# A change to a kernel

A Trainium2 kernel in Tile. Each change is traced through the code before it is run; then its result is given, and at the end why.

## The inputs

From the reference program:

~~~python
D_MODEL = 1024
BATCH = 1
SEQ = 2048
DEPTH = 2
CHUNK = 64
TM_HEAD = 64
TM_WIDTH = D_MODEL // 2
TM_HEADS = TM_WIDTH // TM_HEAD
TM_DECAY_RANK = 64
TM_AICL_RANK = 64
TM_LN_EPS = 64e-5
SC_WIDTH = D_MODEL // 2
SC_KERNEL = 3
CF_WIDTH = D_MODEL // 2
CF_KERNEL = 31
SSD_HEAD = 64
SSD_WIDTH = D_MODEL // 2
SSD_HEADS = SSD_WIDTH // SSD_HEAD
SSD_STATE = 128
SSD_GROUPS = 2
SSD_HPG = SSD_HEADS // SSD_GROUPS
SSD_CONV = 4
SSD_XBC = SSD_WIDTH + 2 * SSD_GROUPS * SSD_STATE
TM_COLS = 4 * TM_WIDTH + TM_DECAY_RANK + TM_AICL_RANK
SC_COLS = 4 * SC_WIDTH
EVEN_COLS = TM_COLS + SC_COLS
CF_COLS = 3 * CF_WIDTH
SSD_COLS = SSD_WIDTH + SSD_XBC + SSD_HEADS
ODD_COLS = CF_COLS + SSD_COLS
NORM_EPS = 1e-6
kernel_name = "hybrid_rwkv7_shortconv_conformer_ssd_trunk"
_first_inputs = setup_inputs
_narrow_inputs = setup_inputs
~~~

The reference program's inputs, by name, type and shape:

~~~text
x: float32 [1, 2048, 1024]
c: float32 [1, 1024]
ada_w: float32 [2, 1024, 3072]
ada_b: float32 [2, 3072]
norm_pre: float32 [2, 1024]
norm_post: float32 [2, 1024]
ev_w_in: float32 [1, 1024, 4224]
ev_w_out: float32 [1, 1024, 1024]
tm_mu: float32 [1, 2176]
tm_w0: float32 [1, 512]
tm_w2: float32 [1, 64, 512]
tm_a0: float32 [1, 512]
tm_a2: float32 [1, 64, 512]
tm_k_k: float32 [1, 8, 64]
tm_k_a: float32 [1, 8, 64]
tm_r_k: float32 [1, 8, 64]
tm_lnx_g: float32 [1, 512]
tm_lnx_b: float32 [1, 512]
sc_conv_w: float32 [1, 3, 512]
od_w_in: float32 [1, 1024, 3080]
od_w_out: float32 [1, 1024, 1024]
cf_conv_w: float32 [1, 31, 512]
cf_conv_b: float32 [1, 512]
cf_ln_g: float32 [1, 512]
cf_ln_b: float32 [1, 512]
ssd_conv_w: float32 [1, 4, 1024]
ssd_conv_b: float32 [1, 1024]
ssd_dt_bias: float32 [1, 8]
ssd_a_log: float32 [1, 8]
ssd_d: float32 [1, 8]
ssd_norm_g: float32 [1, 512]
~~~

## The kernel

This version passes the check below. Parts that the changes do not touch are left out, as marked.

~~~python
from contextlib import ExitStack
import numpy as np
import concourse.bass as bass
import concourse.tile as tile
from concourse import mybir
from concourse._compat import with_exitstack
F32 = mybir.dt.float32
F32R = mybir.dt.float32r
BF16 = mybir.dt.bfloat16
AF = mybir.ActivationFunctionType
ALU = mybir.AluOpType
AX = mybir.AxisListType
PSUM = bass.MemoryType.PSUM
DRAM = bass.MemoryType.DRAM
P = 128
D = 1024
KT = D // P
HALF = 1024
BL = 512
CH = 64
# ... lines 21 to 27 stand in the diff
_OFF = {}
_n = 0
for _name, _w in _COLS:
    _OFF[_name] = (_n, _n + _w)
    _n += _w
NCOL = _n
_CONST = [("ident", 128), ("maskbd", 128), ("onesbd", 128), ("tri", 128), ("parity", 2), ("xinit", 512)]
# ... lines 35 to 40 left out
def host_constants():
    c = np.zeros((P, NCONST + 512), np.float32)
    i = np.arange(P)
    c[:, slice(*_COFF["ident"])] = np.eye(P)
    s, t = i[:, None] % CH, np.arange(CH)[None, :]
    c[:, slice(*_COFF["maskbd"])] = np.concatenate([s < t, s <= t], 1)
    c[:, slice(*_COFF["onesbd"])] = i[:, None] // CH == i[None, :] // CH
    c[:, slice(*_COFF["tri"])] = i[:, None] <= i[None, :]
    dup = (i % 32) // 16
    c[:, slice(*_COFF["parity"])] = dup[:, None] == np.arange(2)[None, :]
    x = np.zeros((P, 16, 32), np.float32)
    for j in range(16):
        x[i, j, 2 * j + dup] = 1.0
    c[:, slice(*_COFF["xinit"])] = x.reshape(P, 512)
    return c
class Job:
    def __init__(self, load, evac, pre=None, mm=None):
        self.load, self.evac, self.pre, self.mm = load, evac, pre, mm
class Trunk:
# ... lines 60 to 89 stand in the diff
    def cst(self, name):
        lo, hi = _COFF[name]
        return self.cc[:, lo:hi]
    def setup(self):
        nc, I = self.nc, self.I
        self.cp = self.const.tile([P, NCOL], F32, name="cp")
        nc.sync.dma_start(out=self.cp, in_=I["cols"])
# ... lines 97 to 103 stand in the diff
            n[0] += w
            return d[:, n[0] - w:n[0]]
        V = nc.vector
        self.omu = take(17)
        V.tensor_scalar(out=self.omu, in0=self.col("mu"), scalar1=-1.0, scalar2=1.0, op0=ALU.mult, op1=ALU.add)
        self.hw0, self.ha0 = take(4), take(4)
        V.tensor_scalar(out=self.hw0, in0=self.col("w0"), scalar1=0.5, scalar2=None, op0=ALU.mult)
        V.tensor_scalar(out=self.ha0, in0=self.col("a0"), scalar1=0.5, scalar2=None, op0=ALU.mult)
        self.hka, self.omhka = take(4), take(4)
        V.tensor_scalar(out=self.hka, in0=self.col("k_a"), scalar1=0.5, scalar2=None, op0=ALU.mult)
        V.tensor_scalar(out=self.omhka, in0=self.col("k_a"), scalar1=-0.5, scalar2=1.0, op0=ALU.mult, op1=ALU.add)
        self.nkk = take(4)
        V.tensor_scalar(out=self.nkk, in0=self.col("k_k"), scalar1=-1.0, scalar2=None, op0=ALU.mult)
        self.lnxg8 = take(4)
        V.tensor_scalar(out=self.lnxg8, in0=self.col("lnx_g"), scalar1=8.0, scalar2=None, op0=ALU.mult)
        self.hsdb = take(8)
        V.tensor_scalar(out=self.hsdb, in0=self.col("sd_b"), scalar1=0.5, scalar2=None, op0=ALU.mult)
        self.hcfg, self.hcflb = take(4), take(4)
        V.tensor_scalar(out=self.hcfg, in0=self.col("cf_g"), scalar1=0.5, scalar2=None, op0=ALU.mult)
        V.tensor_scalar(out=self.hcflb, in0=self.col("cf_lb"), scalar1=0.5, scalar2=None, op0=ALU.mult)
        self.carry = self.const.tile([P, 17 + 8], F32, name="carry")
        V.memset(self.carry, 0.0)
        self.ones = self.const.tile([P, P], F32, name="ones")
# ... lines 127 to 163 stand in the diff
        for hb in range(2):
            ps = self.tr.tile([P, BL], F32, name="tr")
# ... lines 166 to 174 stand in the diff
        self.nc.scalar.copy(out=hi, in_=raw)
        (eng or self.nc.gpsimd).tensor_tensor(out=lo, in0=raw, in1=hi.bitcast(F32), op=ALU.subtract)
    def load_w(self, src, eng=None):
        r = self.raw(src)
        w = []
        for z in range(2):
            t = self.wp.tile([P, 2, BL], F32R, name="w")
            self.split(t[:, 0], t[:, 1], r[:, z * BL:(z + 1) * BL], eng)
            w.append(t)
        return lambda i, k: w[k // 4][:, i, (k % 4) * P:(k % 4 + 1) * P]
    def proj(self, ps, w, a):
        n = 0
        for k in range(KT):
            for i, j in ((0, 0), (0, 1), (1, 0)):
                self.nc.tensor.matmul(ps, lhsT=w(i, k), rhs=a[:, j, k * BL:(k + 1) * BL],
                                      start=(k == 0 and i + j == 0), stop=(k == KT - 1 and i == 1))
# ... lines 191 to 292 stand in the diff
        p = self.st
        self.SC = p.tile([P, 16, 2, P], F32, name="SC")
        self.AR = p.tile([P, 16, P], F32, name="AR")
        self.BKT = p.tile([P, 16, 2, CH], F32, name="BKT")
        self.UV = p.tile([P, 16, 2, CH], F32, name="UV")
        self.scal = p.tile([P, 16, 2], F32, name="scal")
# ... lines 299 to 309 left out
    def mixed(self, ps, ti, tag, bufs=1):
        nc = self.nc
        q = self.t.tile([P, BL + 1], F32, name="q", bufs=2)
        nc.scalar.activation(out=q[:, 1:BL + 1], in_=ps, func=AF.Copy, scale=self.col("mu", ti, ti + 1))
        nc.gpsimd.tensor_copy(q[:, 0:1], self.carry[:, ti:ti + 1])
        nc.gpsimd.tensor_copy(self.carry[:, ti:ti + 1], q[:, BL:BL + 1])
# ... lines 316 to 322 stand in the diff
        def evac_wda(bl, ps):
            self.wda[bl] = self.mixed(ps, 16, "wda", 2)
            A.activation(out=self.wda[bl][0:64], in_=self.wda[bl][0:64], func=AF.Tanh)
        jobs = [Job(W(16), evac_wda)]
# ... lines 327 to 333 stand in the diff
        t = self.t
        mult, add = ALU.mult, ALU.add
        R = (slice(0, 64), slice(64, 128))
        mask = self.cst("maskbd")
        pc = slice(p, p + 1)
        c3 = lambda ap: ap.rearrange("p (c t) -> p c t", t=CH)
        Pt, PI, E, kf, BK, bv, sg = ([None, None] for _ in range(7))
        cs = [slice(0, 8), slice(8, 16)]
        w2 = [None]
        def decay(bl):
            if bl == 0:
                w2[0] = t.tile([P, P], F32, name="w2a2")
                nc.sync.dma_start(out=w2[0], in_=self.I["w2a2"][:, p * P:(p + 1) * P])
            ps = self.tr.tile([P, BL], F32, name="tr")
            TE.matmul(ps, lhsT=w2[0][R[0]], rhs=self.wda[bl][R[0]], start=True, stop=True)
            lw = t.tile([P, BL], F32, name="tA")
            A.activation(out=lw, in_=ps, func=AF.Tanh, scale=0.5, bias=self.hw0[:, pc])
            V.tensor_scalar(out=lw, in0=lw, scalar1=-DECAY, scalar2=-DECAY, op0=mult, op1=add)
            V.tensor_tensor_scan(out=lw, data0=self.reset, data1=lw, initial=0.0, op0=mult, op1=add)
            ps = self.tr.tile([P, BL], F32, name="tr")
            TE.matmul(ps, lhsT=w2[0][R[1]], rhs=self.wda[bl][R[1]], start=True, stop=True)
            th = t.tile([P, BL], F32, name="tD", bufs=2)
            A.activation(out=th, in_=ps, func=AF.Tanh, scale=0.5, bias=self.ha0[:, pc])
            pt = t.tile([P, 8, CH + 1], F32, name="tP", bufs=2)
# ... lines 358 to 360 left out
            A.activation(out=pi, in_=lw, func=AF.Exp, scale=-1.0)
# ... lines 362 to 365 left out
        def evac_k(bl, ps):
            while self.chain_done < (bl + 1) * 8:
                self.tick()
# ... lines 369 to 373 left out
            bk = BK[bl] = t.tile([P, 8, P], F32, name="BK", bufs=2)
# ... lines 375 to 379 left out
            self.bg.append(norm(bl, kap))
        def norm(bl, kap):
            ps = self.tr.tile([P, 4, 2, CH], F32, name="tr")
            for q in range(4):
                TE.transpose(out=ps[:, q].rearrange("p r n -> p (r n)"), in_=kap[:, q * P:(q + 1) * P], identity=self.ident)
            yield
            sq = t.tile([P, 4, 2, CH], F32, name="tA")
            A.activation(out=sq, in_=ps, func=AF.Square)
            ss = self.small.tile([P, 4, 2], F32, name="kss")
            V.tensor_reduce(out=ss, in_=sq, axis=AX.X, op=add)
            V.tensor_scalar(out=ss, in0=ss, scalar1=1e-24, scalar2=None, op0=ALU.max)
            V.reciprocal(out=ss, in_=ss)
            for r in range(2):
                for par in range(2):
                    V.tensor_scalar(out=self.scal[R[1 - r], bl * 8 + par:bl * 8 + 8:2, r], in0=ss[R[par], :, r],
                                    scalar1=-0.5, scalar2=None, op0=mult)
            yield
        def evac_r(bl, ps):
            rm = self.mixed(ps, p, "tG", 2)
            V.tensor_tensor(out=self.AR[:, cs[bl], CH:P], in0=c3(rm), in1=Pt[bl][:, :, 1:CH + 1], op=mult)
            V.scalar_tensor_tensor(out=kf[bl], in0=rm, scalar=self.col("r_k", p, p + 1), in1=kf[bl], op0=mult, op1=mult)
            self.bg.append(scores(bl))
        def scores(bl):
            for c4 in range(2):
                pss = []
                for r in range(2):
                    ps = self.tr.tile([P, 4, P], F32, name="tr")
                    pss.append(ps)
                for c in range(4):
                    for r in range(2):
                        TE.matmul(pss[r][:, c], lhsT=BK[bl][R[r], c4 * 4 + c], rhs=self.AR[R[r], bl * 8 + c4 * 4 + c], start=True, stop=True)
# ... lines 411 to 417 left out
            pss = []
            for r in range(2):
                ps = self.tr.tile([P, 8, CH], F32, name="tr")
# ... lines 421 to 436 left out
            ps = self.tr.tile([P, BL], F32, name="tr")
# ... lines 438 to 441 left out
            ps = self.tr.tile([P, 4, 2, CH], F32, name="tr")
# ... lines 443 to 451 left out
            th = t.tile([P, BL], F32, name="tA")
# ... lines 453 to 457 left out
        for bl in range(2):
# ... lines 459 to 463 left out
    def inverse(self):
        nc = self.nc
        V, A, TE = nc.vector, nc.scalar, nc.tensor
# ... lines 467 to 469 left out
        mult, add = ALU.mult, ALU.add
        TT = t.tile([P, 32, 32], F32, name="BK", bufs=2)
        quad = [(1 - q // 2, q % 2, slice(q * 32, q * 32 + 32)) for q in range(4)]
        for hd, blk, rows in quad:
            src = SC[rows, :, hd, blk * 32:blk * 32 + 32].rearrange("p c t -> p t c").unsqueeze(2).broadcast_to([32, 32, 2, 16])
# ... lines 475 to 489 left out
        XF = t.tile([P, 32, 16, 2], F32, name="BK", bufs=2)
        V.tensor_tensor(out=XF, in0=X.rearrange("p j t -> p t j").unsqueeze(3).broadcast_to([P, 32, 16, 2]),
                        in1=self.cst("parity").unsqueeze(1).unsqueeze(1).broadcast_to([P, 32, 16, 2]), op=mult)
        XT = t.tile([P, 32, 2, 16], F32, name="BK", bufs=2)
        V.transpose(out=XT, in_=XF)
# ... lines 495 to 500 left out
        ps = self.tr.tile([P, 16, 32], F32, name="tr")
# ... lines 502 to 507 left out
        ps = self.tr.tile([P, 16, 32], F32, name="tr")
# ... lines 509 to 514 left out
    def wkv_chunk(self, p, c, yp):
        nc = self.nc
        V, A, G, TE = nc.vector, nc.scalar, nc.gpsimd, nc.tensor
        SC, AR, UV, BKT = self.SC, self.AR, self.UV, self.BKT
# ... lines 519 to 523 left out
        zp = self.ch.tile([P, CH], F32, name="ch")
# ... lines 525 to 530 left out
        up = self.ch.tile([P, CH], F32, name="ch")
# ... lines 532 to 537 left out
        sps = self.ch.tile([P, CH], F32, name="ch")
# ... lines 539 to 541 left out
        V.scalar_tensor_tensor(out=sn, in0=sps, scalar=PL, in1=sp, op0=ALU.mult, op1=ALU.add)
# ... lines 543 to 549 left out
    def wkv_out(self, h, p, bl, yp, bv, sg):
        nc = self.nc
        V, A, G, TE = nc.vector, nc.scalar, nc.gpsimd, nc.tensor
        add, mult = ALU.add, ALU.mult
# ... lines 554 to 556 left out
        m = self.small.tile([P, 8], F32, name="ym")
        V.tensor_reduce(out=m, in_=y, axis=AX.X, op=add)
        V.tensor_scalar(out=m, in0=m, scalar1=1.0 / CH, scalar2=None, op0=mult)
        V.tensor_tensor(out=y, in0=y, in1=m.unsqueeze(2).broadcast_to([P, 8, CH]), op=ALU.subtract)
        yield
        sq = self.t.tile([P, 8, CH], F32, name="tA")
        A.activation(out=sq, in_=y, func=AF.Square)
        v = self.small.tile([P, 8], F32, name="yv")
        V.tensor_reduce(out=v, in_=sq, axis=AX.X, op=add)
# ... lines 566 to 569 left out
        V.tensor_tensor(out=y, in0=y, in1=v.unsqueeze(2).broadcast_to([P, 8, CH]), op=mult)
        yield
        ps = self.tr.tile([P, BL], F32, name="tr")
        for q in range(4):
            TE.transpose(out=ps[:, q * P:(q + 1) * P], in_=y[:, 2 * q:2 * q + 2].rearrange("p a n -> p (a n)"), identity=self.ident)
        yield
        o = self.t.tile([P, BL], F32, name="yo", bufs=2)
        A.activation(out=o, in_=ps, func=AF.Identity, scale=self.lnxg8[:, p:p + 1], bias=self.col("lnx_b", p, p + 1))
        V.tensor_tensor(out=o, in0=o, in1=bv[bl], op=add)
        V.scalar_tensor_tensor(out=o, in0=o, scalar=0.5, in1=sg[bl], op0=mult, op1=mult)
# ... lines 580 to 583 left out
    def shortconv_jobs(self, h, g, W):
        nc = self.nc
        V, A, G = nc.vector, nc.scalar, nc.gpsimd
        add, mult = ALU.add, ALU.mult
        t = self.t
        hs, us = [None, None], [None, None]
        w = self.col("sc_w")
# ... lines 591 to 605 left out
        def evac_g(bl, ps):
            th = t.tile([P, BL], F32, name="tA")
            A.activation(out=th, in_=ps, func=AF.Tanh, scale=0.5)
# ... lines 609 to 612 left out
    def odd_setup(self):
        nc = self.nc
        V = nc.vector
        p = self.st
        mult = ALU.mult
        self.cfw = p.tile([P, 124], F32, name="cfw")
        V.tensor_scalar(out=self.cfw, in0=self.col("cf_w"), scalar1=0.5, scalar2=None, op0=mult)
        self.sdw = p.tile([P, 40], F32, name="sdw")
        V.tensor_scalar(out=self.sdw, in0=self.cp[:, _OFF["sd_w"][0]:_OFF["sd_b"][1]], scalar1=0.5, scalar2=None, op0=mult)
        self.na = p.tile([P, 8], F32, name="na")
        nc.scalar.activation(out=self.na, in_=self.col("a_log"), func=AF.Exp)
        V.tensor_scalar(out=self.na, in0=self.na, scalar1=-1.0, scalar2=None, op0=mult)
        self.ccf = p.tile([P, 4, 30], F32, name="ccf")
        V.memset(self.ccf, 0.0)
        self.csd = p.tile([P, 8, 3], F32, name="csd")
        V.memset(self.csd, 0.0)
# ... lines 629 to 635 stand in the diff
        jobs = [Job(self.load_dt, lambda bl, ps: self.evac_dt(b, st, ps), mm=self.mm_dt)]
        for g in range(2):
            jobs.append(Job(W(20 + g), lambda bl, ps, g=g: self.evac_xbc(4 + g, st, ps)))
        for g in range(2):
            jobs.append(Job(W(22 + g), lambda bl, ps, g=g: self.evac_xbc(6 + g, st, ps)))
        for j in range(4):
            jobs.append(Job(W(16 + j), lambda bl, ps, j=j: self.evac_xbc(j, st, ps)))
        for j in range(4):
            jobs.append(Job(W(12 + j), lambda bl, ps, j=j: self.evac_gate(st["sz"], j, ps, "sz")))
        cf = []
        for j in range(4):
            cf.append(Job(W(4 + j), lambda bl, ps, j=j: self.evac_glu(st, j, ps)))
            cf.append(Job(W(j), lambda bl, ps, j=j: self.evac_val(st, j, ps)))
        cg = [Job(W(8 + j), lambda bl, ps, j=j: self.evac_gate(st["cg"], j, ps, "cg")) for j in range(4)]
        def last(bl, ps, f=jobs[-1].evac):
            f(bl, ps)
            for q in range(4):
                self.bg.append(self.ssd_chunk(b, q, st))
        jobs[-1].evac = last
        def last(bl, ps, f=cg[-1].evac):
            f(bl, ps)
            self.bg.append(self.conf_out(b, st))
        cg[-1].evac = last
        return jobs + cf + cg
    def evac_gate(self, out, j, ps, tag):
        out[j] = th = self.t.tile([P, BL], F32, name=tag, bufs=4)
        self.nc.scalar.activation(out=th, in_=ps, func=AF.Tanh, scale=0.5)
        self.nc.vector.scalar_tensor_tensor(out=th, in0=th, scalar=1.0, in1=ps, op0=ALU.add, op1=ALU.mult)
    def evac_glu(self, st, g, ps):
        st["th"] = self.t.tile([P, BL], F32, name="tA")
        self.nc.scalar.activation(out=st["th"], in_=ps, func=AF.Tanh, scale=0.5)
    def evac_val(self, st, g, ps):
        nc = self.nc
        V, G = nc.vector, nc.gpsimd
        u = self.t.tile([P, BL + 30], F32, name="u", bufs=2)
        G.tensor_copy(u[:, 0:30], self.ccf[:, g])
        V.scalar_tensor_tensor(out=u[:, 30:BL + 30], in0=st["th"], scalar=1.0, in1=ps, op0=ALU.add, op1=ALU.mult)
        G.tensor_copy(self.ccf[:, g], u[:, BL:BL + 30])
        self.bg.append(self.conv31(st, g, u))
    def conv31(self, st, g, u):
        nc = self.nc
        V, A, G = nc.vector, nc.scalar, nc.gpsimd
        add, mult = ALU.add, ALU.mult
        w = lambda j: self.cfw[:, 4 * j + g:4 * j + g + 1]
        acc = st["co"][g] = self.t.tile([P, BL], F32, name="co", bufs=4)
        side = self.t.tile([P, BL], F32, name="cs")
        A.activation(out=acc, in_=u[:, 0:BL], func=AF.Identity, scale=w(0), bias=self.col("cf_b", g, g + 1))
        A.mul(out=side, in_=u[:, 1:BL + 1], mul=w(1))
        pool = list(range(2, 2 + POOL_TAPS))
        dve = list(range(2 + POOL_TAPS, 31))
        while dve:
# ... lines 687 to 689 left out
            if pool:
                j = pool.pop(0)
                pr = self.t.tile([P, BL], F32, name="pr", bufs=2)
                A.mul(out=pr, in_=u[:, j:j + BL], mul=w(j))
                G.tensor_tensor(out=side, in0=pr, in1=side, op=add)
            yield
        assert not pool
        V.tensor_tensor(out=acc, in0=acc, in1=side, op=add)
        yield
    def conf_out(self, b, st):
        nc = self.nc
        V, A, G, TE = nc.vector, nc.scalar, nc.gpsimd, nc.tensor
        add, mult = ALU.add, ALU.mult
# ... lines 703 to 705 left out
        for q in range(4):
            ps = self.tr.tile([P, BL], F32, name="tr")
            for g in range(4):
                TE.transpose(out=ps[:, g * P:(g + 1) * P], in_=co[g][:, q * P:(q + 1) * P], identity=self.ident)
            yield
            sts = self.small.tile([P, 6], F32, name="bst")
# ... lines 712 to 722 left out
            ps = self.tr.tile([P, BL], F32, name="tr")
# ... lines 724 to 726 left out
            w = t.tile([P, BL], F32, name="yo", bufs=2)
# ... lines 728 to 738 left out
        V, A, G = nc.vector, nc.scalar, nc.gpsimd
        add, mult = ALU.add, ALU.mult
# ... lines 741 to 752 left out
        V.scalar_tensor_tensor(out=acc, in0=th, scalar=1.0, in1=acc, op0=add, op1=mult)
# ... lines 754 to 760 left out
        ps = self.tr.tile([P, 4, P], F32, name="tr")
# ... lines 762 to 782 left out
    def evac_dt(self, b, st, ps):
        raw = self.t.tile([16, BL], F32, name="tA")
        self.nc.scalar.copy(out=raw, in_=ps[0:16])
        self.bg.insert(0, self.ssd_dt(b, st, raw))
    def ssd_dt(self, b, st, raw):
        nc = self.nc
        V, A, G, TE = nc.vector, nc.scalar, nc.gpsimd, nc.tensor
        add, mult = ALU.add, ALU.mult
        t = self.t
        ps = self.tr.tile([P, 4, 16], F32, name="tr")
# ... lines 793 to 799 left out
        V.tensor_tensor(out=z, in0=r[:, :, 0:8], in1=r[:, :, 8:16], op=add)
        V.tensor_tensor(out=z, in0=z, in1=self.col("dt_b").unsqueeze(1).broadcast_to([P, 4, 8]), op=add)
        V.scalar_tensor_tensor(out=u, in0=z, scalar=-1.0, in1=z, op0=mult, op1=ALU.max)
        A.activation(out=u, in_=u, func=AF.Exp, scale=-1.0)
        yield
        V.tensor_scalar(out=s, in0=u, scalar1=2.0, scalar2=None, op0=add)
        V.reciprocal(out=s, in_=s)
        V.tensor_tensor(out=u, in0=u, in1=s, op=mult)
        V.tensor_tensor(out=s, in0=u, in1=u, op=mult)
        V.tensor_scalar(out=h, in0=s, scalar1=1.0 / 17, scalar2=None, op0=mult)
# ... lines 810 to 812 left out
        V.scalar_tensor_tensor(out=h, in0=h, scalar=1.0, in1=u, op0=add, op1=mult)
        V.tensor_scalar(out=z, in0=z, scalar1=0.0, scalar2=None, op0=ALU.max)
        V.scalar_tensor_tensor(out=dt, in0=h, scalar=2.0, in1=z, op0=mult, op1=add)
        V.tensor_tensor(out=da, in0=dt, in1=self.na.unsqueeze(1).broadcast_to([P, 4, 8]), op=mult)
        yield
        ps = self.tr.tile([P, 4, 8], F32, name="tr")
        TE.matmul(ps, lhsT=self.cst("tri"), rhs=da, start=True, stop=True)
# ... lines 820 to 822 left out
        ps = self.tr.tile([32, P], F32, name="tr")
        TE.transpose(out=ps, in_=acs.rearrange("p c h -> p (c h)"), identity=self.ident)
        at = t.tile([32, P], F32, name="at")
# ... lines 826 to 832 left out
    def ssd_chunk(self, b, q, st):
        nc = self.nc
        V, A, G, TE = nc.vector, nc.scalar, nc.gpsimd, nc.tensor
        add, mult, sub = ALU.add, ALU.mult, ALU.subtract
        t = self.t
        dt, acs, el, ad, B, C, sz = (st[n] for n in ("dt", "acs", "el", "ad", "B", "C", "sz"))
        ts = slice(q * P, (q + 1) * P)
        hb = lambda ap, n=CH: ap.unsqueeze(2).broadcast_to([P, 8, n])
# ... lines 841 to 843 left out
        nc.sync.dma_start(out=rep, in_=ad[q * 8:(q + 1) * 8].unsqueeze(0).broadcast_to([P, 8, P]))
        ps = self.tr.tile([P, 4, P], F32, name="tr")
        for g in range(2):
            TE.matmul(ps[:, g], lhsT=B[g][:, ts], rhs=C[g][:, ts], start=True, stop=True)
            TE.transpose(out=ps[:, 2 + g], in_=B[g][:, ts], identity=self.ident)
        yield
        cb = t.tile([P, 2, P], F32, name="cb")
        V.tensor_tensor(out=cb, in0=ps[:, 0:2], in1=self.cst("tri").unsqueeze(1).broadcast_to([P, 2, P]), op=mult)
        BT = t.tile([P, 2, P], F32, name="BT")
        A.copy(out=BT, in_=ps[:, 2:4])
        cd = self.small.tile([P, 8], F32, name="cd")
        A.activation(out=cd, in_=rep[:, :, P - 1], func=AF.Exp)
        de = self.small.tile([P, 8], F32, name="de")
        V.tensor_tensor(out=de, in0=rep[:, :, P - 1], in1=acs[:, q], op=sub)
        A.activation(out=de, in_=de, func=AF.Exp)
        xd = t.tile([P, BL], F32, name="xd")
        V.tensor_tensor(out=h3(xd), in0=x, in1=hb(dt[:, q]), op=mult)
        yield
        xw = t.tile([P, BL], F32, name="xw")
        V.tensor_tensor(out=h3(xw), in0=h3(xd), in1=hb(de), op=mult)
# ... lines 864 to 868 left out
        for g in range(2):
            V.tensor_tensor(out=rep[:, 4 * g:4 * g + 4], in0=rep[:, 4 * g:4 * g + 4],
                            in1=cb[:, g:g + 1].broadcast_to([P, 4, P]), op=mult)
        yield
        sps = self.ch.tile([P, BL], F32, name="ch")
        for g in range(2):
            TE.matmul(sps[:, g * 256:(g + 1) * 256], lhsT=BT[:, g], rhs=xw[:, g * 256:(g + 1) * 256], start=True, stop=True)
        yo = self.yps.tile([P, BL], F32, name="yp")
        for g in range(2):
            TE.matmul(yo[:, g * 256:(g + 1) * 256], lhsT=C[g][:, ts], rhs=self.S[:, g * 256:(g + 1) * 256], start=True, stop=True)
# ... lines 879 to 883 left out
        V.tensor_tensor(out=h3(sn), in0=h3(self.S), in1=hb(cd), op=mult)
        V.tensor_tensor(out=sn, in0=sn, in1=sps, op=add)
        self.S = sn
        y = t.tile([P, BL], F32, name="sy")
        V.tensor_tensor(out=h3(y), in0=h3(yo), in1=hb(el[:, q]), op=mult)
        yield
        V.tensor_tensor(out=h3(xw), in0=x, in1=hb(self.col("sd_d")), op=mult)
        V.tensor_tensor(out=y, in0=y, in1=xw, op=add)
        V.tensor_tensor(out=y, in0=y, in1=yd, op=add)
        ps = self.tr.tile([P, BL], F32, name="tr")
        for j in range(4):
            TE.transpose(out=ps[:, j * P:(j + 1) * P], in_=sz[j][:, ts], identity=self.ident)
        yield
        V.tensor_tensor(out=y, in0=y, in1=ps, op=mult)
        sq = t.tile([P, BL], F32, name="th", bufs=2)
        ss = self.small.tile([P, 1], F32, name="ss")
        A.activation(out=sq, in_=y, func=AF.Square, accum_out=ss)
        self.rstd(ss, SSDW, 4e-6)
        yield
        yield
        V.tensor_scalar(out=y, in0=y, scalar1=ss, scalar2=None, op0=mult)
        yield
        ps = self.tr.tile([P, 4, P], F32, name="tr")
        for j in range(4):
            TE.transpose(out=ps[:, j], in_=y[:, j * P:(j + 1) * P], identity=self.ident)
        yield
        o = t.tile([P, 4, P], F32, name="yo", bufs=2)
        V.tensor_tensor(out=o, in0=ps, in1=self.col("sd_ng").unsqueeze(2).broadcast_to([P, 4, P]), op=mult)
        nc.sync.dma_start(out=self.y[1][b][:, 4:8, ts], in_=o)
        yield
SSDW = 512
POOL_TAPS = 9
def tile_trunk(ctx, tc, I, out, T):
# ... lines 917 to 964 stand in the diff
        "sd_b": col(a["ssd_conv_b"]), "sd_ng": col(a["ssd_norm_g"]), "dt_b": rep(a["ssd_dt_bias"]), "a_log": rep(a["ssd_a_log"]),
        "sd_d": rep(a["ssd_d"]),
    }
    f["cols"] = np.concatenate([parts[n] for n, _ in _COLS], 1)
    f["consts"] = host_constants()
    return {n: np.ascontiguousarray(v, dtype=np.float32) if v.dtype == np.float32 else v for n, v in f.items()}
def kernel(**inputs):
    import concourse.bacc as bacc
    from concourse.bass_utils import run_bass_kernel_spmd
    T = inputs["x"].shape[1]
    nc = bacc.Bacc("TRN2", target_bir_lowering=False, num_devices=1)
    arrays, I = {}, {}
    for n, v in lay_out(inputs).items():
        arrays[f"in_{n}_dram"] = v
        I[n] = nc.dram_tensor(f"in_{n}_dram", v.shape, mybir.dt.from_np(v.dtype), kind="ExternalInput").ap()
    out = nc.dram_tensor("out_0_dram", (T, D), F32, kind="ExternalOutput").ap()
    with tile.TileContext(nc) as tc, ExitStack() as ctx:
        tile_trunk(ctx, tc, I, out, T)
    r = run_bass_kernel_spmd(nc, [arrays], core_ids=[0])
    return r.results[0]["out_0_dram"].reshape(1, T, D)
~~~

## The check

Each version is built for the chip and then run in the instruction-level simulator with its race detector on. The run must end, and the outputs must be finite and agree with the reference within bounds. A version can fail by a data race, a semaphore race, a deadlock, NaN or inf, wrong values, a read of memory that it has not written, or a refusal by the build. The simulator fills memory that was never written with NaN and refuses most reads of bytes that still belong to an earlier tile. Tile gives a tile its slot at its first write; tiles of one tag take their slots in the order in which the code first writes them, while other ready work may be reordered; a deadlock over slots is found when the kernel is built. The race detector takes semaphore waits and drains, with what follows from them, as order. Queue order serves between TensorE's matmuls and transposes, except in the row-tile case below; on another engine it does not order a compute instruction's write after an earlier compute instruction's read, whatever the distance. It also counts as data races, when nothing orders them, two engines on one PSUM bank and 32-partition quadrant, reads included; two matmuls from different row tiles of one tiling mode into one bank and quadrant; and two Pool instructions in which different Q7 cores both read or both write the same 16 partitions, the cores being counted from each operand's start partition. A wait on an engine's compute instruction covers its earlier compute instructions. Most reads of SBUF or PSUM bytes last written under another tensor's name are refused, padding included.

## Change 1, to the kernel above

~~~diff
--- before.py
+++ after.py
@@ -21,7 +21,7 @@
 TM_TILES = 17
 DECAY = 0.5 * float(np.exp(-0.5))
 _COLS = [
-    ("ada_b", 48), ("norm_pre", 16), ("norm_post", 16), ("mu", 17), ("w0", 4), ("a0", 4), ("k_k", 4),
+    ("c", 8), ("ada_b", 48), ("norm_pre", 16), ("norm_post", 16), ("mu", 17), ("w0", 4), ("a0", 4), ("k_k", 4),
     ("k_a", 4), ("r_k", 4), ("lnx_g", 4), ("lnx_b", 4), ("sc_w", 12), ("cf_w", 124), ("cf_b", 4),
     ("cf_g", 4), ("cf_lb", 4), ("sd_w", 32), ("sd_b", 8), ("sd_ng", 4), ("dt_b", 8), ("a_log", 8), ("sd_d", 8),
 ]
@@ -60,30 +60,45 @@
     def __init__(self, ctx, tc, I, out, T, dbg=None):
         self.ctx, self.tc, self.nc, self.I, self.out, self.T = ctx, tc, tc.nc, I, out, T
         self.NH = T // HALF
-        self.bg = []
+        self.bg, self.urgent, self.slow = [], [], []
+        self.held = False
+        self.h, self.wo = {}, {}
         nc = self.nc
         pool = lambda n, b, **k: ctx.enter_context(tc.tile_pool(name=n, bufs=b, **k))
         self.const = pool("const", 1)
         self.act = pool("act", 2)
         self.wp = pool("wp", 4)
-        self.xp = pool("xp", 4)
+        self.xp = pool("xp", 2)
         self.small = pool("small", 3)
         self.pp = pool("pp", 3, space=PSUM)
         self.tr = pool("tr", 2, space=PSUM)
         self.ch = pool("ch", 1, space=PSUM)
         self.yps = pool("yps", 2, space=PSUM)
         self.dram = pool("dram", 1, space=DRAM)
-    def tick(self, n=1):
-        for _ in range(n):
-            if not self.bg:
-                return
+    def step(self, queue):
+        held = False
+        if queue:
             try:
-                next(self.bg[0])
+                held = next(queue[0])
             except StopIteration:
-                self.bg.pop(0)
-    def drain(self, gen=None):
-        while self.bg and (gen is None or gen in self.bg):
-            self.tick()
+                queue.pop(0)
+        return held
+    def side(self):
+        if self.urgent and not self.held:
+            self.step(self.urgent)
+        else:
+            self.held = self.step(self.slow)
+    def tick(self):
+        self.step(self.bg)
+        self.side()
+    def drain(self, *queues):
+        for queue in queues:
+            while queue:
+                self.step(queue)
+    def ready(self, made, key):
+        while key not in made:
+            self.side()
+        return made[key]
     def col(self, name, a=0, b=None):
         lo, hi = _OFF[name]
         return self.cp[:, lo + a:(hi if b is None else lo + b)]
@@ -97,7 +112,7 @@
         self.cc = self.const.tile([P, NCONST], F32, name="cc")
         nc.scalar.dma_start(out=self.cc, in_=I["consts"][:, :NCONST])
         self.ident = self.cst("ident")
-        d = self.const.tile([P, 80], F32, name="derived")
+        d = self.const.tile([P, 88], F32, name="derived")
         self.derived = d
         n = [0]
         def take(w):
@@ -127,37 +142,42 @@
         V.memset(self.ones, 1.0)
         self.nhalf = self.const.tile([P, 8], F32, name="nhalf")
         V.memset(self.nhalf, -0.5)
-        self.ada, self.gp = {}, {}
+        self.gp = {}
+        self.cact = take(8)
+        nc.scalar.activation(out=self.cact, in_=self.col("c"), func=AF.Tanh, scale=0.5)
+        V.scalar_tensor_tensor(out=self.cact, in0=self.cact, scalar=1.0, in1=self.col("c"), op0=ALU.add, op1=ALU.mult)
+        V.tensor_scalar(out=self.cact, in0=self.cact, scalar1=0.5, scalar2=None, op0=ALU.mult)
+        self.mod = [self.const.tile([P, 24], F32, name=f"mod{l}") for l in range(2)]
+        self.gs = [self.const.tile([P, 16], F32, name=f"gs{l}") for l in range(2)]
         self.yready = [0, 0]
         NBLK = self.T // BL
         self.y = [[self.dram.tile([P, KT, BL], F32, name=f"y{l}_{b}") for b in range(NBLK)] for l in range(2)]
         self.x1 = [self.dram.tile([P, D], F32, name=f"x1_{t}") for t in range(self.T // P)]
-    def modulation(self, l):
-        nc, I = self.nc, self.I
+    def mod_tile(self, l, j, r):
+        nc = self.nc
+        ps = self.ch.tile([P, 1], F32, name="ch")
+        for k in range(KT):
+            nc.tensor.matmul(ps, lhsT=r[:, k * P:(k + 1) * P], rhs=self.cact[:, k:k + 1], start=k == 0, stop=k == KT - 1)
+        m = self.mod[l][:, j:j + 1]
+        nc.vector.tensor_tensor(out=m, in0=ps, in1=self.col("ada_b", 24 * l + j, 24 * l + j + 1), op=ALU.add)
+        if 8 <= j < 16:
+            nc.vector.scalar_tensor_tensor(out=self.gs[l][:, j - 8:j - 7], in0=m, scalar=1.0,
+                                           in1=self.col("norm_pre", 8 * l + j - 8, 8 * l + j - 7), op0=ALU.add, op1=ALU.mult)
+        if j >= 16:
+            nc.vector.tensor_tensor(out=self.gs[l][:, j - 8:j - 7], in0=m, in1=self.col("norm_post", 8 * l + j - 16, 8 * l + j - 15),
+                                    op=ALU.mult)
+    def modulation(self, l, tiles, spread):
+        for j in tiles:
+            r = self.raw(self.I["ada_w"][l, j], "h")
+            for _ in range(spread):
+                yield True
+            self.mod_tile(l, j, r)
+            yield
+    def gate_row(self, l):
+        nc = self.nc
         V = nc.vector
-        crow = self.xp.tile([P, D], F32, name="x")
-        nc.sync.dma_start(out=crow, in_=I["c"][0:1, :].broadcast_to([P, D]))
-        cact = self.xp.tile([P, D], F32, name="x")
-        nc.scalar.activation(out=cact, in_=crow, func=AF.Tanh, scale=0.5)
-        V.scalar_tensor_tensor(out=cact, in0=cact, scalar=1.0, in1=crow, op0=ALU.add, op1=ALU.mult)
-        mod = self.const.tile([P, 24], F32, name=f"mod{l}")
-        for j in range(24):
-            at = self.xp.tile([P, D], F32, name="x") if l or j % 2 else self.t.tile([P, D], F32, name="BK", bufs=2)
-            nc.sync.dma_start(out=at, in_=I["ada_w"][l, j])
-            V.scalar_tensor_tensor(out=at, in0=at, scalar=0.5, in1=cact, op0=ALU.mult, op1=ALU.mult, accum_out=mod[:, j:j + 1])
-            yield
-        V.tensor_tensor(out=mod, in0=mod, in1=self.col("ada_b", 24 * l, 24 * l + 24), op=ALU.add)
-        shift = mod[:, 0:8]
-        gs = self.const.tile([P, 16], F32, name=f"gs{l}")
-        V.scalar_tensor_tensor(out=gs[:, 0:8], in0=mod[:, 8:16], scalar=1.0, in1=self.col("norm_pre", 8 * l, 8 * l + 8),
-                               op0=ALU.add, op1=ALU.mult)
-        V.tensor_tensor(out=gs[:, 8:16], in0=mod[:, 16:24], in1=self.col("norm_post", 8 * l, 8 * l + 8), op=ALU.mult)
-        self.ada[l] = (gs, shift)
-    def gate_row(self, l):
-        nc = self.nc
-        V = nc.vector
-        gs = self.ada[l][0]
-        dg = self.xp.tile([P, 8, P], F32, name="x")
+        gs = self.gs[l]
+        dg = self.xp.tile([P, 8, P], F32, name="h")
         V.tensor_tensor(out=dg, in0=self.ident.unsqueeze(1).broadcast_to([P, 8, P]),
                         in1=gs[:, 8:16].unsqueeze(2).broadcast_to([P, 8, P]), op=ALU.mult)
         gp = self.const.tile([P, D], F32, name="gp")
@@ -166,9 +186,10 @@
             for q in range(4):
                 nc.tensor.matmul(ps[:, q * P:(q + 1) * P], lhsT=self.ones, rhs=dg[:, hb * 4 + q], start=True, stop=True)
             V.tensor_copy(gp[:, hb * BL:(hb + 1) * BL], ps)
-        return gp
-    def raw(self, src):
-        r = self.xp.tile([P, D], F32, name="x")
+            yield True
+        self.gp[l] = gp
+    def raw(self, src, tag="x"):
+        r = self.xp.tile([P, D], F32, name=tag)
         self.nc.sync.dma_start(out=r if len(src.shape) == 2 else r.rearrange("p (k t) -> p k t", k=src.shape[1]), in_=src)
         return r
     def split(self, hi, lo, raw, eng=None):
@@ -191,102 +212,156 @@
                 n += 1
                 if n % 4 == 0:
                     self.tick()
-    def run_jobs(self, jobs, acts):
-        nxt = jobs[0].load()
-        for n, job in enumerate(jobs):
-            w, nxt = nxt, None
-            for bl, a in enumerate(acts):
-                if job.pre:
-                    job.pre(bl)
-                ps = self.pp.tile([P, BL], F32, name="pp")
-                if bl == 0 and n + 1 < len(jobs):
-                    nxt = jobs[n + 1].load()
-                (job.mm or self.proj)(ps, w, a)
-                job.evac(bl, ps)
-    def hblock(self, l, b):
-        nc = self.nc
-        gs, shift = self.ada[l]
+    def run_jobs(self, jobs, acts, freed):
+        N, B = len(jobs), len(acts)
+        if B == 1:
+            order = [(n, 0) for n in range(N)]
+        else:
+            order = [(n, bl) for m in range(2, N - 2) for n, bl in ((m, 0), (m, 1))]
+            pair = lambda n: [(n, 0), (n + 1, 0), (n, 1), (n + 1, 1)]
+            order = pair(0) + order + pair(N - 2)
+        w, todo, uses, left = {}, list(range(N)), [B] * N, [N] * B
+        for n, bl in order:
+            job = jobs[n]
+            if n not in w:
+                w[n] = jobs[todo.pop(0)].load()
+            a = self.ready(self.h, acts[bl])
+            if job.pre:
+                job.pre(bl)
+            ps = self.pp.tile([P, BL], F32, name="pp")
+            if todo and len(w) < 2:
+                w[todo[0]] = jobs[todo.pop(0)].load()
+            (job.mm or self.proj)(ps, w[n], a)
+            uses[n] -= 1
+            if not uses[n]:
+                del w[n]
+            left[bl] -= 1
+            if not left[bl]:
+                freed(bl)
+            job.evac(bl, ps)
+    def norm_rows(self, x):
+        nc = self.nc
+        ss = self.small.tile([P, 1], F32, name="ss")
+        ss2 = self.small.tile([P, 2], F32, name="ss2")
+        sq = self.t.tile([P, BL], F32, name="tA")
+        for z in range(2):
+            nc.scalar.activation(out=sq, in_=x[:, z * BL:(z + 1) * BL], func=AF.Square, accum_out=ss2[:, z:z + 1])
+        nc.vector.tensor_tensor(out=ss, in0=ss2[:, 0:1], in1=ss2[:, 1:2], op=ALU.add)
+        self.rstd(ss, D, 1e-6)
+        nc.vector.tensor_scalar(out=x, in0=x, scalar1=ss, scalar2=None, op0=ALU.mult)
+    def to_columns(self, l, a, xs, d0, nd, off):
+        nc = self.nc
+        n = len(xs) * P
+        ps = self.tr.tile([P, BL], F32, name="tr")
+        for dd in range(nd):
+            for q, x in enumerate(xs):
+                nc.tensor.transpose(out=ps[:, dd * n + q * P:dd * n + (q + 1) * P], in_=x[:, (d0 + dd) * P:(d0 + dd + 1) * P],
+                                    identity=self.ident)
+        for dd in range(nd):
+            d = d0 + dd
+            tmp = self.t.tile([P, n], F32, name="yo", bufs=2)
+            nc.scalar.activation(out=tmp, in_=ps[:, dd * n:(dd + 1) * n], func=AF.Identity,
+                                 scale=self.gs[l][:, d:d + 1], bias=self.mod[l][:, d:d + 1])
+            o = slice(d * BL + off, d * BL + off + n)
+            nc.vector.tensor_copy(a[:, 0, o], tmp)
+            nc.vector.tensor_tensor(out=a[:, 1, o], in0=tmp, in1=a.bitcast(F32)[:, 0, o], op=ALU.subtract)
+    def x_rows(self, l, t, x):
+        self.nc.sync.dma_start(out=x, in_=self.I["x"][t * P:(t + 1) * P] if l == 0 else self.x1[t])
+        return x
+    def hblock(self, l, b, spread=1):
+        a = None
+        for half in range(2):
+            xs = [self.x_rows(l, b * 4 + half * 2 + q, self.xp.tile([P, D], F32, name="h")) for q in range(2)]
+            yield True
+            for x in xs:
+                self.norm_rows(x)
+            for _ in range(spread):
+                yield True
+            if a is None:
+                a = self.act.tile([P, 2, KT * BL], F32R, name="act")
+            for g in range(4):
+                self.to_columns(l, a, xs, 2 * g, 2, half * 256)
+                for _ in range(spread):
+                    yield True
+        self.h[l, b] = a
+    def first_block(self):
+        xs = [self.x_rows(0, t, self.t.tile([P, D], F32, name="x0", bufs=4)) for t in range(4)]
+        r = {}
+        for d in range(KT):
+            for j in (8 + d, d):
+                r[j] = self.t.tile([P, D], F32, name="ada", bufs=16)
+                self.nc.sync.dma_start(out=r[j], in_=self.I["ada_w"][0, j])
+        for x in xs:
+            self.norm_rows(x)
         a = self.act.tile([P, 2, KT * BL], F32R, name="act")
-        for half in range(2):
-            xs = []
-            for q in range(2):
-                t = b * 4 + half * 2 + q
-                x = self.xp.tile([P, D], F32, name="x")
-                nc.sync.dma_start(out=x, in_=self.I["x"][t * P:(t + 1) * P] if l == 0 else self.x1[t])
-                ss = self.small.tile([P, 1], F32, name="ss")
-                sq = self.t.tile([P, BL], F32, name="tA")
-                ss2 = self.small.tile([P, 2], F32, name="ss2")
-                for z in range(2):
-                    nc.scalar.activation(out=sq, in_=x[:, z * BL:(z + 1) * BL], func=AF.Square, accum_out=ss2[:, z:z + 1])
-                nc.vector.tensor_tensor(out=ss, in0=ss2[:, 0:1], in1=ss2[:, 1:2], op=ALU.add)
-                self.rstd(ss, D, 1e-6)
-                nc.vector.tensor_scalar(out=x, in0=x, scalar1=ss, scalar2=None, op0=ALU.mult)
-                xs.append(x)
-            for g in range(4):
-                ps = self.tr.tile([P, BL], F32, name="tr")
-                for dd in range(2):
-                    for q in range(2):
-                        nc.tensor.transpose(out=ps[:, dd * 256 + q * P:dd * 256 + (q + 1) * P],
-                                            in_=xs[q][:, (2 * g + dd) * P:(2 * g + dd + 1) * P], identity=self.ident)
-                for dd in range(2):
-                    d = 2 * g + dd
-                    tmp = self.t.tile([P, 256], F32, name="yo", bufs=2)
-                    nc.scalar.activation(out=tmp, in_=ps[:, dd * 256:(dd + 1) * 256], func=AF.Identity,
-                                         scale=gs[:, d:d + 1], bias=shift[:, d:d + 1])
-                    o = d * BL + half * 256
-                    nc.vector.tensor_copy(a[:, 0, o:o + 256], tmp)
-                    nc.vector.tensor_tensor(out=a[:, 1, o:o + 256], in0=tmp, in1=a.bitcast(F32)[:, 0, o:o + 256], op=ALU.subtract)
-        return a
+        for d in range(KT):
+            for j in (8 + d, d):
+                self.mod_tile(0, j, r[j])
+            self.to_columns(0, a, xs, d, 1, 0)
+        self.h[0, 0] = a
     def rstd(self, ss, n, eps):
         nc = self.nc
         nc.gpsimd.tensor_scalar(out=ss, in0=ss, scalar1=1.0 / n, scalar2=eps, op0=ALU.mult, op1=ALU.add)
         nc.gpsimd.tensor_tensor(out=ss, in0=ss, in1=self.nhalf[:, 0:1], op=ALU.pow)
-    def out_proj(self, l, tiles):
-        nc, I = self.nc, self.I
+    def w_out(self, l, dh, spread=0):
+        w = self.act.tile([P, 2, KT * BL], F32R, name="act")
+        for k in range(0, KT, 2):
+            s = slice(k * BL, (k + 2) * BL)
+            r = self.raw(self.I["w_out"][l, dh][:, s], "h")
+            for _ in range(spread):
+                yield True
+            self.split(w[:, 0, s], w[:, 1, s], r, self.nc.vector)
+            self.wo[l, dh] = w
+            for kk in (k, k + 1):
+                self.wo[l, dh, kk] = w
+            yield
+    def out_proj(self, l, order, freed):
+        nc = self.nc
         V = nc.vector
-        if l not in self.gp:
-            self.gp[l] = self.gate_row(l)
-        gp = self.gp[l]
-        ws = []
-        for dh in range(2):
-            w = self.act.tile([P, 2, KT * BL], F32R, name="act")
-            for k in range(0, KT, 2):
-                s = slice(k * BL, (k + 2) * BL)
-                self.split(w[:, 0, s], w[:, 1, s], self.raw(I["w_out"][l, dh][:, s]), V)
-            ws.append(w)
-        tiles = list(tiles)
-        def load(t):
+        gp = self.ready(self.gp, l)
+        tiles = list(range(self.T // P))
+        y, pss, uses = {}, {}, [0, 0]
+        def load():
+            t = tiles.pop(0)
             while self.yready[l] <= t:
                 self.tick()
             b, o = t // 4, (t % 4) * P
-            return self.load_w(self.y[l][b][:, :, o:o + P])
-        nxt = load(tiles[0])
-        for t in tiles:
-            y = nxt
-            x = self.xp.tile([P, D], F32, name="x")
-            nc.sync.dma_start(out=x, in_=I["x"][t * P:(t + 1) * P] if l == 0 else self.x1[t])
-            pss = []
-            ss2 = self.small.tile([P, 2], F32, name="ss2")
-            for dh in range(2):
-                if dh == 1 and t != tiles[-1]:
-                    nxt = load(t + 1)
-                ps = self.pp.tile([P, BL], F32, name="pp")
-                for k in range(KT):
-                    for i, j in ((0, 0), (0, 1), (1, 0)):
-                        nc.tensor.matmul(ps, lhsT=y(i, k), rhs=ws[dh][:, j, k * BL:(k + 1) * BL],
-                                         start=(k == 0 and i + j == 0), stop=(k == KT - 1 and i == 1))
-                    if k % 2:
-                        self.tick()
-                sq = self.t.tile([P, BL], F32, name="tA")
-                nc.scalar.activation(out=sq, in_=ps, func=AF.Square, accum_out=ss2[:, dh:dh + 1])
-                pss.append(ps)
+            y[t] = self.load_w(self.y[l][b][:, :, o:o + P])
+        load()
+        for t, dh in order:
+            if t not in y:
+                load()
+            ps = self.pp.tile([P, BL], F32, name="pp")
+            if tiles and len(y) < 2:
+                load()
+            for k in range(KT):
+                w = self.ready(self.wo, (l, dh, k))
+                for i, j in ((0, 0), (0, 1), (1, 0)):
+                    nc.tensor.matmul(ps, lhsT=y[t](i, k), rhs=w[:, j, k * BL:(k + 1) * BL],
+                                     start=(k == 0 and i + j == 0), stop=(k == KT - 1 and i == 1))
+                if k % 2:
+                    self.tick()
+            uses[dh] += 1
+            if uses[dh] == self.T // P:
+                freed(dh)
+            if dh == 0:
+                ss2 = self.small.tile([P, 2], F32, name="ss2")
+                pss[t] = [ss2]
+            pss[t].append(ps)
+            sq = self.t.tile([P, BL], F32, name="tA")
+            nc.scalar.activation(out=sq, in_=ps, func=AF.Square, accum_out=pss[t][0][:, dh:dh + 1])
+            if dh == 0:
+                continue
+            del y[t]
+            ss2, *ps = pss.pop(t)
+            x = self.x_rows(l, t, self.xp.tile([P, D], F32, name="x"))
             ss = self.small.tile([P, 1], F32, name="ss")
             V.tensor_tensor(out=ss, in0=ss2[:, 0:1], in1=ss2[:, 1:2], op=ALU.add)
             self.rstd(ss, D, 1e-6)
-            for dh in range(2):
+            for z in range(2):
                 o = self.t.tile([P, BL], F32, name="yo", bufs=2)
-                V.scalar_tensor_tensor(out=o, in0=pss[dh], scalar=ss, in1=gp[:, dh * BL:(dh + 1) * BL], op0=ALU.mult, op1=ALU.mult)
-                nc.gpsimd.tensor_tensor(out=x[:, dh * BL:(dh + 1) * BL], in0=x[:, dh * BL:(dh + 1) * BL], in1=o, op=ALU.add)
+                V.scalar_tensor_tensor(out=o, in0=ps[z], scalar=ss, in1=gp[:, z * BL:(z + 1) * BL], op0=ALU.mult, op1=ALU.mult)
+                nc.gpsimd.tensor_tensor(out=x[:, z * BL:(z + 1) * BL], in0=x[:, z * BL:(z + 1) * BL], in1=o, op=ALU.add)
             nc.sync.dma_start(out=self.x1[t] if l == 0 else self.out[t * P:(t + 1) * P], in_=x)
     def even_setup(self):
         nc = self.nc
@@ -316,7 +391,7 @@
         o = self.t.tile([P, BL], F32, name=tag, bufs=bufs)
         nc.vector.scalar_tensor_tensor(out=o, in0=ps, scalar=self.omu[:, ti:ti + 1], in1=q[:, 0:BL], op0=ALU.mult, op1=ALU.add)
         return o
-    def even(self, h, acts):
+    def even(self, h, acts, freed):
         A = self.nc.scalar
         W = lambda ti: (lambda: self.load_w(self.I["w_in0"][ti]))
         self.wda = [None, None]
@@ -327,7 +402,7 @@
         for g in range(4):
             jobs += self.rwkv_jobs(h, g, W)
             jobs += self.shortconv_jobs(h, g, W)
-        self.run_jobs(jobs, acts)
+        self.run_jobs(jobs, acts, freed)
     def rwkv_jobs(self, h, p, W):
         nc = self.nc
         V, A, G, TE = nc.vector, nc.scalar, nc.gpsimd, nc.tensor
@@ -629,7 +704,7 @@
         s = p.tile([P, BL], F32, name="S", bufs=2)
         V.memset(s, 0.0)
         self.S = s
-    def odd(self, b, a):
+    def odd(self, b):
         W = lambda ti: (lambda: self.load_w(self.I["w_in1"][ti]))
         st = {"B": [None] * 2, "C": [None] * 2, "sz": [None] * 4, "co": [None] * 4, "cg": [None] * 4}
         st["xT"] = self.t.tile([P, 4, BL], F32, name="xT")
@@ -917,48 +992,59 @@
     k = Trunk(ctx, tc, I, out, T)
     k.setup()
     NH = T // HALF
+    NB = T // BL
+    with ExitStack() as e:
+        k.t = e.enter_context(tc.tile_pool(name="start", bufs=1))
+        k.first_block()
     with ExitStack() as e:
         k.st = e.enter_context(tc.tile_pool(name="st0", bufs=1))
         k.t = e.enter_context(tc.tile_pool(name="t0", bufs=1))
         k.even_setup()
-        for _ in k.modulation(0):
-            pass
+        k.urgent.append(k.hblock(0, 1))
+        k.slow += [k.modulation(0, range(16, 24), 6), k.gate_row(0), k.modulation(1, range(24), 6)]
         for h in range(NH):
-            acts = [k.hblock(0, 2 * h), k.hblock(0, 2 * h + 1)]
-            k.even(h, acts)
-        k.out_proj(0, range(T // P))
-        for _ in k.modulation(1):
-            pass
-        k.drain()
+            k.even(h, [(0, 2 * h), (0, 2 * h + 1)],
+                   lambda bl: k.urgent.append(k.hblock(0, 2 * h + 2 + bl) if h + 1 < NH else k.w_out(0, bl)))
+        k.drain(k.slow)
+        n = T // P
+        k.out_proj(0, [(t, dh) for t in range(n - 2) for dh in range(2)] + [(t, dh) for dh in range(2) for t in (n - 2, n - 1)],
+                   lambda dh: (k.slow if dh else k.urgent).append(k.hblock(1, dh, 8 * dh or 1)))
+        k.drain(k.urgent, k.bg)
     with ExitStack() as e:
         k.st = e.enter_context(tc.tile_pool(name="st1", bufs=1))
         k.t = e.enter_context(tc.tile_pool(name="t1", bufs=1))
         k.odd_setup()
-        for b in range(T // BL):
-            a = k.hblock(1, b)
-            k.run_jobs(k.odd(b, a), [a])
-        k.out_proj(1, range(T // P))
-        k.drain()
+        k.slow.append(k.gate_row(1))
+        for b in range(NB):
+            def freed(bl):
+                if b + 2 < NB:
+                    k.slow.append(k.hblock(1, b + 2, 8))
+                elif b + 2 == NB:
+                    k.slow.append(k.w_out(1, 0, 8))
+                else:
+                    k.urgent.append(k.w_out(1, 1))
+            k.run_jobs(k.odd(b), [(1, b)], freed)
+        k.out_proj(1, [(t, dh) for t in range(n) for dh in range(2)], lambda dh: None)
+        k.drain(k.bg)
     return k
 def lay_out(inputs):
     a = {n: np.asarray(v) for n, v in inputs.items()}
     f = {}
     f["x"] = np.ascontiguousarray(a["x"][0])
-    f["c"] = a["c"]
-    f["ada_w"] = np.ascontiguousarray(a["ada_w"].transpose(0, 2, 1)).reshape(2, 24, P, D)
-    w = a["ev_w_in"][0]
-    f["w_in0"] = np.ascontiguousarray(w.reshape(KT, P, w.shape[1] // P, P).transpose(2, 1, 0, 3)).reshape(-1, P, D)
+    tiles = lambda w: np.ascontiguousarray(w.reshape(KT, P, w.shape[1] // P, P).transpose(2, 1, 0, 3)).reshape(-1, P, D)
+    f["ada_w"] = np.stack([tiles(w) for w in a["ada_w"]])
+    f["w_in0"] = tiles(a["ev_w_in"][0])
     w = a["od_w_in"][0]
     pad = np.zeros((D, 112), np.float32)
     w = np.concatenate([w, w[:, -8:], pad], 1)
-    f["w_in1"] = np.ascontiguousarray(w.reshape(KT, P, w.shape[1] // P, P).transpose(2, 1, 0, 3)).reshape(-1, P, D)
+    f["w_in1"] = tiles(w)
     w = np.stack([a["ev_w_out"][0], a["od_w_out"][0]])
     f["w_out"] = np.ascontiguousarray(w.reshape(2, KT, P, 2, BL).transpose(0, 3, 2, 1, 4)).reshape(2, 2, P, KT * BL)
     f["w2a2"] = np.concatenate([a["tm_w2"][0], a["tm_a2"][0]], 0)
     col = lambda v: np.ascontiguousarray(np.asarray(v).reshape(-1, P).T)
     rep = lambda v: np.ascontiguousarray(np.broadcast_to(np.asarray(v).reshape(1, -1), (P, np.asarray(v).size)))
     parts = {
-        "ada_b": col(a["ada_b"]), "norm_pre": col(a["norm_pre"]), "norm_post": col(a["norm_post"]), "mu": col(a["tm_mu"]),
+        "c": col(a["c"]), "ada_b": col(a["ada_b"]), "norm_pre": col(a["norm_pre"]), "norm_post": col(a["norm_post"]), "mu": col(a["tm_mu"]),
         "w0": col(a["tm_w0"]), "a0": col(a["tm_a0"]), "k_k": col(a["tm_k_k"]), "k_a": col(a["tm_k_a"]), "r_k": col(a["tm_r_k"]),
         "lnx_g": col(a["tm_lnx_g"]), "lnx_b": col(a["tm_lnx_b"]), "sc_w": col(a["sc_conv_w"]), "cf_w": col(a["cf_conv_w"]),
         "cf_b": col(a["cf_conv_b"]), "cf_g": col(a["cf_ln_g"]), "cf_lb": col(a["cf_ln_b"]), "sd_w": col(a["ssd_conv_w"]),
~~~

### Trace

1. The hunks, in order.
- `_COLS` gains `("c", 8)`.
- `__init__` adds queues `urgent`, `slow`; `xp` drops to 2 slots, now with tags "x" and "h". `tick`/`drain` are rewritten; `ready` is new.
- `derived` grows from 80 to 88 columns.
- Modulation moves to TensorE: `mod_tile` uses PSUM tag "ch"; `mod`, `gs` become const tiles.
- `gate_row` stores `self.gp[l]`; `raw` gets a tag.
- `run_jobs` gets an explicit order of (job, block), a dictionary `w` and list `todo`, over tags "w" (4 slots) and "pp" (3).
- `hblock` and `w_out` become generators over tag "act" (2 slots); `first_block` uses a pool "start".
- `out_proj` takes an order and a `freed` callback.
- `even`, `odd`, `tile_trunk` and `lay_out` follow.

2. Columns. Does `take(8)` fit? The printed takes are 17+4+4+4+4+4+4+8+4+4 = 57, and 8 more make 65, below 88. "c" is first in `_COLS` and `parts` is indexed by name, so the concatenation agrees. `col(a["c"])` of 1024 values gives [128, 8].

3. Modulation layout. `tiles(w)` takes [1024, 3072] to [j, p, k, m] flattened to [24, 128, 1024]. The lhsT `r[:, k * P:(k + 1) * P]` is rows k*128+p against output columns j*128+m, and `cact[:, k:k+1]` holds c[k*128+p]. The product is the wanted [128, 1], with 8 matmuls and start at k = 0. silu is (tanh(c/2)+1)*c*0.5, as written. Values close.

4. `mod_tile` operands. PSUM is read by VectorE with one PSUM input (`in0=ps`) and an SBUF column; legal. For j in 8..15, `gs` column j-8 is written; for j in 16..23, column j-8 in 8..15. `to_columns` at d reads `gs[:, d]` and `mod[:, d]`, produced by j = 8+d and j = d just before it in `first_block`. Every byte has its writer.

5. Space of "start". "ada" 16 × 4 KiB, "x0" 4 × 4 KiB, "yo" 2 × 2 KiB and "tA" 2 KiB give 86 KiB. With `act` 64, `wp` 16, `xp` 2 tags × 2 × 4 = 16, `small` about 2 and const of roughly 9 KiB the total is about 193 KiB, below 208 KiB by well over 5 KiB. `xp` keeps its old total of 16 KiB for the later pools.

6. `run_jobs`, even layer. The printed jobs are one for `wda` plus four groups; the job lists of the groups are left out, but `TM_TILES = 17` and the 16 short-conv tiles (`SC_COLS` = 2048) give N = 33. B = 2. The order starts (0,0), (1,0), (0,1), (1,1), then (2,0), (2,1), and ends with the pair of 31 and 32.

7. The prefetch line is `w[todo[0]] = jobs[todo.pop(0)].load()`. Which is evaluated first? Python evaluates the right side of an assignment before the subscript of its target. The pop therefore happens first, and `todo[0]` then names the next job. Trip (0,0): `w[n] = jobs[todo.pop(0)].load()` gives w[0] = load of job 0, harmless since n is fixed; todo = [1, 2, ...]. Then the prefetch pops 1, loads job 1's weights and stores them under key 2. State: w = {0: L0, 2: L1}, todo = [2, 3, ...].

8. Trip (1,0): 1 is not in w, so `w[1] = jobs[todo.pop(0)].load()` loads job 2's weights. State: {0: L0, 2: L1, 1: L2}, three loads alive. Each `load_w` writes two tiles of tag "w", and `self.wp = pool("wp", 4)` has four slots, so only two loads fit.

9. Can L2 get slots? L0 and L1 fill all four. L0's last reader is the projection of (0,1): `uses[0]` starts at 2 and reaches 0 only there. L1, under key 2, is read only at (2,0) and (2,1). So L2's first write waits for the matmuls of (0,1). The projection of (1,0) reads L2 and is the first write of its "pp" tile. The tile of (0,1) has the same tag and comes later in the code, so it is first written after that of (1,0). Thus L2 waits for (0,1), (0,1) for (1,0), and (1,0) for L2. Three free "pp" slots do not help, because the first writes of a tag keep code order. That is a cycle.

10. Would tracing stop earlier, with an index error at `todo[0]` on an empty list? Middle trip m = 4: prefetch pops 5 and stores it under 6, todo = [6, ...]; at m = 5 the miss pops 6 and stores it under 5. At even m the prefetch takes m+1 into key m+2. At m = 30 it pops 31 and leaves todo = [32], so `w[32]` = L31. At (31,0) the miss pops 32; todo is empty and `if todo` skips. No exception for N = 33. The odd layer has 1+2+2+4+4+8+4 = 25 jobs, odd too: n = 22 pops 23 into key 24, n = 23 pops 24, and it ends cleanly. Tracing is not stopped by this line.

11. Were there no cycle, values would be wrong as well: job 1 computes with w_in0 tile data of job 2, and job 2 with that of job 1, and so on through every pair. That is a second fault, met only when the kernel runs.

12. Remaining places. `ready(self.h, (0,1))` at trip (0,1) calls `side`, which steps `urgent` holding `hblock(0, 1)`; it returns after setting `self.h[0, 1]`, so Python leaves the loop. A held generator alternates through `slow`, and `self.held` falls to False on its plain yield or its end. In `out_proj`, `load` stores under its own local t, so `y` has at most two entries, matching four "w" slots. The last order (n-2,0), (n-1,0), (n-2,1) holds three "pp" tiles, equal to the pool, and the next waits only for (n-2)'s evacuation, which is already emitted.

13. Weighing. The swapped keys are certain by Python's evaluation order. They leave three loads needing six slots of four at the second projection, and the release lies behind a later tile of tag "pp". Scheduling comes before any simulation, so the slot cycle should be met before the wrong values. The forecast is a deadlock reported by the build.

Verdict before the run: it deadlocks (chance of passing: 4 in 100).

### Result

The version deadlocked.

~~~text
DeadlockException: Deadlock detected!
Tile tP_2062 (needed by I-2063, InstMemset from kernel.py::433) is waiting for a slot of tag 'tP' (without tag= or offset=, a tile's tag is its name) of pool 't0' (bufs=2); all of that tag's slots are held by tP_624, tP_806.
Tile w_606 (needed by I-607, InstTensorCopy from kernel.py::196) is waiting for a slot of tag 'w' (without tag= or offset=, a tile's tag is its name) of pool 'wp' (bufs=4); all of that tag's slots are held by w_483, w_486, w_492, w_495.
Tile x_1019 (needed by I-1020, InstDMACopy from kernel.py::193) is waiting for a slot of tag 'x' (without tag= or offset=, a tile's tag is its name) of pool 'xp' (bufs=2); all of that tag's slots are held by x_604, x_869.
Tile w2a2_2050 (needed by I-2051, InstDMACopy from kernel.py::421) is waiting for a slot of tag 'w2a2' (without tag= or offset=, a tile's tag is its name) of pool 't0' (bufs=1); all of that tag's slots are held by w2a2_612.
Tile h_1736 (needed by I-1737, InstDMACopy from kernel.py::193) is waiting for a slot of tag 'h' (without tag= or offset=, a tile's tag is its name) of pool 'xp' (bufs=2); all of that tag's slots are held by h_1449, h_1602.
If the tiles on a line above must be live at the same time, raise bufs= for their tag or give some of them another tag.
  line 1067, in kernel: with tile.TileContext(nc) as tc, ExitStack() as ctx:
~~~

## Trying a fix

Steps 7 to 9 found this fault. In the message, `w_606` is the first write of the third load; `w_483`, `w_486` (likely job 0) and `w_492`, `w_495` (job 1 under key 2) hold all four slots of `wp`. The prefetch must use the popped number as its key.

~~~diff
--- before.py
+++ after.py
@@ -231,5 +231,6 @@
             ps = self.pp.tile([P, BL], F32, name="pp")
             if todo and len(w) < 2:
-                w[todo[0]] = jobs[todo.pop(0)].load()
+                m = todo.pop(0)
+                w[m] = jobs[m].load()
             (job.mm or self.proj)(ps, w[n], a)
             uses[n] -= 1
~~~

Key and load now agree: `w` holds jobs 0 and 1 through the first pair, and job 2 is loaded at (1,1), after the last read of job 0. At most two loads need four slots, and the pairings of weights are right too. No space is added. The risk is a hidden cycle, such as `norm_rows` taking the single "tA" slot between `evac_glu` and `evac_val`, or a race in left-out lines; passing is still more likely. Chance of passing: 82 in 100.

The patched version passed the check.

The pass confirms that a matching key and load clear the build, and this check finds no second fault behind the first; the patched version was not run on a chip. The patch cures the fault and gives up no overlap or part of the change. The forecast's "holds jobs 0 and 1 through the first pair" goes too far: `del w[n]` drops job 0 at (0, 1). The line `w[n] = jobs[todo.pop(0)].load()` needs no edit: once the prefetch uses the popped number as its key, only job 0 misses, and it pops its own number. In the failing version the same line stores job 2's weights under key 1.

## Why change 1 failed

Python evaluates the right side of an assignment before the subscript of its target, a rule of the language that acts through this code; by the stated Tile rule, the first writes of one tag keep code order. Before the change `w, nxt = nxt, None` handed each load to its own job with no key, and both blocks of a job ran before the next, so two loads were the most alive. The "pp" edge of the circle is inferred, since the message lists no "pp" tile.

On a chip. The build stops while the instructions are being ordered, so no program exists and nothing reaches a chip.

The trace in hindsight. Steps 7 to 9 decided it, and the message bears out their count of slots. Two side remarks are false. Step 1 says that `mod` and `gs` become const tiles; the old `modulation` already took both from `self.const`, and the change only moves their tile() calls into `setup`. Step 12: "A held generator alternates through `slow`"; in fact `side` returns to `slow` on each call while `self.held` is True, and turns back to `urgent` only after a plain yield or the generator's end. Step 6's N = 33 leans on job lists left out, and step 5's const figure is rough; the slot cycle of steps 7 to 9 needs neither. The swapped weights of step 11 follow from the same line but were not run, and the patched version does not have them. Its pass settles the doubts about space and the `ready` loops for this check.

To carry over. Where a prefetch stores into a dictionary under a key read from the same list that its right side pops, evaluate the right side first and write out keys and live loads for the first trips, then compare the tiles of those loads with the pool's slots.
